# A change to a kernel

A Trainium2 kernel in raw Bass. Each change is traced through the code before it is run; then its result is given, and at the end why.

## The inputs

From the reference program:

~~~python
D_MODEL = 1024
BATCH = 1
SEQ = 512
DEPTH = 1
GLA_HEADS = 4
GLA_DK = 128
GLA_DV = 256
GLA_GATE_RANK = 16
GLA_GATE_NORM = 16.0
GLA_CHUNK = 64
SWA_HEADS = 16
SWA_KV_HEADS = 4
SWA_HEAD_DIM = 64
SWA_WINDOW = 128
SWA_BLOCK = 128
ROPE_THETA = 500000.0
ROPE_DIM = SWA_HEAD_DIM // 4
PEER_HEADS = 8
PEER_NKEYS = 128
PEER_EXPERTS = PEER_NKEYS * PEER_NKEYS
PEER_QDIM = 256
PEER_TOPK = 16
PEER_TOKEN_BLOCK = 128
NORM_EPS = 1e-6
GLA_KW = GLA_HEADS * GLA_DK
GLA_VW = GLA_HEADS * GLA_DV
SWA_QW = SWA_HEADS * SWA_HEAD_DIM
SWA_KVW = SWA_KV_HEADS * SWA_HEAD_DIM
IN_SPLITS = (GLA_KW, GLA_KW, GLA_VW, GLA_VW, GLA_GATE_RANK, SWA_QW, SWA_KVW, SWA_KVW, D_MODEL, D_MODEL)
IN_WIDTH = sum(IN_SPLITS)
IN_SPLIT_POINTS = tuple(int(v) for v in np.cumsum(IN_SPLITS)[:-1])
DEPTH_2 = 2
N_MIXERS = 2
GDN_K_HEADS = 8
GDN_V_HEADS = 16
GDN_HEAD_K = 128
GDN_HEAD_V = 128
GDN_CONV = 4
GDN_CHUNK = 64
GDN_QK = GDN_K_HEADS * GDN_HEAD_K
GDN_V = GDN_V_HEADS * GDN_HEAD_V
SC_CONV = 3
def setup_inputs(seed=0):
    out = dict(first_inputs(seed))
    for name, value in second_inputs(seed + 1).items():
        if name != "x":
            out[name + "_2"] = value
    return out
def setup_inputs(seed=0):
    import zlib
    import numpy as np
    out = dict(_drawn_inputs(seed))
    spreads = {}
    factors = {'gla_norm_g': 4.431,
     'q_norm_g': 8.0,
     'k_norm_g': 8.0,
     'attn_sinks': 8.0,
     'norm_ffn_g': 8.0}
    for name, (base, spread) in spreads.items():
        noise = np.random.default_rng([zlib.crc32(name.encode()), seed]).standard_normal(out[name].shape)
        drawn = base * np.exp(spread * noise) if base else spread * noise
        out[name] = __import__('jax').numpy.asarray(drawn.astype(out[name].dtype))
    for name, factor in factors.items():
        out[name] = (out[name] * factor).astype(out[name].dtype)
    return out
~~~

## The kernel

This version passes the check below. Parts that the changes do not touch are left out, as marked.

~~~python
from contextlib import ExitStack
import numpy as np
import concourse.bass as bass
from concourse import mybir
F32 = mybir.dt.float32
F32R = mybir.dt.float32r
U32 = mybir.dt.uint32
ALU = mybir.AluOpType
ACT = mybir.ActivationFunctionType
AX_X = mybir.AxisListType.X
P = 128
T = 512
NT = T // P
D = 1024
# ... lines 15 to 18 left out
GLA_H, GLA_DK, GLA_DV, GLA_R = 4, 128, 256, 16
GLA_COLS = 2 * GLA_DK + 2 * GLA_DV
SWA_H, SWA_KV, HD = 16, 4, 64
# ... lines 22 to 24 left out
PEER_H, PEER_K, NKEYS = 8, 16, 128
PEER_DENSE = 3
# ... lines 27 to 35 left out
def after(eng, sem, count):
    if not (isinstance(count, int) and count == 0):
        eng.wait_ge(sem, count)
# ... lines 39 to 55 left out
    def sb(self, name, shape, dt=F32):
        return self.ctx.enter_context(self.nc.sbuf_tensor(f"{self.tag}_{name}", shape, dt))
    def psum(self, name="ps"):
        return self.ctx.enter_context(self.nc.psum_tensor(f"{self.tag}_{name}", [P, 8, 512], F32))
    def sem(self, name):
        self.sems.append(self.nc.alloc_semaphore(f"{self.tag}_{name}"))
        return self.sems[-1]
# ... lines 63 to 70 left out
        ps = ph.psum()
        gain_in, x_in, squared, mean_ok, root_ok, rstd_ok, scaled, turned, hi_ok, lo_ok = (
            ph.sem(n) for n in ("gain_in", "x_in", "squared", "mean_ok", "root_ok", "rstd_ok", "scaled",
                                "turned", "hi_ok", "lo_ok"))
# ... lines 75 to 113 left out
def gla(nc, hh, hl, oa, ident, drams):
    w_dram, glr_dram, gk2_dram, bgk_dram, gain_dram, tri_dram, reset_dram = drams
    with Phase(nc, "gla") as ph:
# ... lines 117 to 151 left out
        ps = ph.psum()
# ... lines 153 to 165 left out
        NS = NCH - 1
# ... lines 167 to 170 left out
        with nc.Block() as block:
# ... lines 172 to 200 left out
                def split(h):
                    act.wait_ge(raw_in, 16 * (h + 1))
                    act.activation(wh[:], raw[:], ACT.Copy).then_inc(w_hi, 1)
# ... lines 204 to 245 left out
                def split(h):
                    dve.wait_ge(w_hi, h + 1)
                    dve.tensor_tensor(wl[:], raw[:], wh[:].bitcast(F32), ALU.subtract).then_inc(w_lo, 1)
# ... lines 249 to 323 left out
            def _(pe):
# ... lines 325 to 334 left out
                def step(h):
# ... lines 336 to 359 left out
                    for n in range(NT):
                        rows = slice(n * P, (n + 1) * P)
# ... lines 362 to 365 left out
                    for c in range(NS):
                        rows = slice((c % 2) * C, (c % 2 + 1) * C)
# ... lines 368 to 383 left out
def swa_heads(nc, hh, hl, qT, kT, v, ident, drams):
    w_dram, qg_dram, kg_dram, cos_dram, sin_dram = drams
    NH = GRP + 1
    with Phase(nc, "sh") as ph:
# ... lines 388 to 398 left out
        ps = ph.psum()
# ... lines 400 to 407 left out
        with nc.Block() as block:
# ... lines 409 to 422 left out
                def split(h):
                    act.wait_ge(raw_in, 16 * (h + 1))
                    if h >= 2:
                        act.wait_ge(proj, (h - 1) * NT)
                    act.activation(wh[h % 2][:], raw[:], ACT.Copy).then_inc(w_hi, 1)
# ... lines 428 to 485 left out
            def _(pe):
                def project(h):
                    pe.wait_ge(w_hi, h + 1)
                    pe.wait_ge(w_lo, h + 1)
                    for n in range(NT):
                        if h:
                            pe.wait_ge(pj_ok, (h - 1) * NT + n + 1)
                        rows = slice(n * P, (n + 1) * P)
# ... lines 494 to 507 left out
def swa_attend(nc, qT, kT, v, ob, ident, drams):
# ... lines 509 to 512 left out
    with Phase(nc, "swa") as ph:
# ... lines 514 to 518 left out
        ps = ph.psum()
# ... lines 520 to 524 left out
        with nc.Block() as block:
# ... lines 526 to 530 left out
            def _(act):
                def exps(u):
                    c = sight(u)
                    act.wait_ge(negm, u + 1)
                    for s in range(GRP):
                        last = act.activation(sc[:, u % SLOTS, s, c], sc[:, u % SLOTS, s, c], ACT.Exp,
                                              bias=nm[:, u, s:s + 1], accum_out=den[:, u, s:s + 1])
# ... lines 538 to 567 left out
            def _(dve):
# ... lines 569 to 593 left out
                for u in range(U):
# ... lines 595 to 600 left out
                    for odd in range(2):
                        rows = slice(odd * HD, (odd + 1) * HD)
# ... lines 603 to 608 left out
            def _(pe):
                def score(u):
# ... lines 611 to 614 left out
                    for s in range(GRP):
                        half = slice((s // 2) * HD, (s // 2 + 1) * HD)
# ... lines 617 to 646 left out
        ps = ph.psum()
# ... lines 648 to 662 left out
                def split(j, u):
                    act.wait_ge(raw_in[u], 16 * (j + 1))
                    after(act, gemm[u], 2 * j)
                    act.activation(wh[u][:], raw[u][:], ACT.Copy).then_inc(w_hi[u], 1)
# ... lines 667 to 680 left out
                def split(j, u):
                    dve.wait_ge(w_hi[u], j + 1)
                    dve.tensor_tensor(wl[u][:], raw[u][:], wh[u][:].bitcast(F32), ALU.subtract).then_inc(w_lo[u], 1)
# ... lines 684 to 711 left out
def out_projection(nc, tag, src, kt, w_dram, res_dram, x, store, post_gain=None):
    CB = 256
    NB = D // CB
    with Phase(nc, tag) as ph:
# ... lines 716 to 719 left out
        ps = ph.psum()
# ... lines 721 to 733 left out
        with nc.Block() as block:
# ... lines 735 to 757 left out
            def _(act):
# ... lines 759 to 765 left out
                for blk in range(NB):
# ... lines 767 to 770 left out
                    for q, part in enumerate(parts(blk)):
# ... lines 772 to 774 left out
                        act.activation(wh[blk % 2][:, part, :], raw[:, part, :], ACT.Copy).then_inc(done, 1)
# ... lines 776 to 790 left out
            def _(dve):
                def split(blk):
                    for q, part in enumerate(parts(blk)):
                        if part.stop == kt:
                            dve.wait_ge(w_hi, blk + 1)
                        else:
                            dve.wait_ge(first_hi, q + 1)
                        done = w_lo if part.stop == kt else first_lo
                        dve.tensor_tensor(wl[blk % 2][:, part, :], raw[:, part, :], wh[blk % 2][:, part, :].bitcast(F32),
                                          ALU.subtract).then_inc(done, 1)
# ... lines 801 to 804 left out
                for blk in range(NB):
                    for n in range(NT):
                        dve.wait_ge(gemm, blk * NT + n + 1)
                        cols = slice(blk * CB, (blk + 1) * CB)
                        bank = ps[:, blk % 2 * 4 + n, 0:CB]
                        if post_gain is None:
                            dve.tensor_tensor(x[:, n, cols], bank, x[:, n, cols], ALU.add).then_inc(x_ok, 1)
                        else:
                            dve.tensor_copy(x[:, n, cols], bank).then_inc(y_ok, 1)
                    if blk + 2 < NB:
                        split(blk + 2)
                if post_gain is not None:
# ... lines 817 to 819 left out
                    dve.tensor_scalar(ms[:], ss[:], 1.0 / D, EPS, ALU.mult, ALU.add).then_inc(ms_ok, 1)
# ... lines 821 to 833 left out
            def _(pe):
                read = y_ok if post_gain is not None else x_ok
                for blk in range(NB):
# ... lines 837 to 841 left out
                    for n in range(NT):
                        rows = slice(n * P, (n + 1) * P)
# ... lines 844 to 864 left out
    def sb(self, name, shape, dt=F32):
        at = self.here
        self.here += (int(np.prod(shape[1:])) * 4 + 31) // 32 * 32
        assert self.here <= self.end, name
        return self.nc.alloc_sbuf_tensor_at(f"{self.tag}_{name}", shape, dt, offset=at)
def peer(nc, hh, hl, x, ident, drams, g_dram, h_dram, load, store):
    pq_dram, keys_dram, iota_dram, u_dram, v_dram, urows_dram = drams
    vrows_dram = v_dram.rearrange("t p e d -> (t p e) d")
    K2 = PEER_K * PEER_K
# ... lines 874 to 885 stand in the diff
        uh = [split.sb(f"uh{i}", [P, KD, UB * P], F32R) for i in range(RING)]
        ul = [split.sb(f"ul{i}", [P, KD, UB * P], F32R) for i in range(RING)]
        split.again()
        gv = [split.sb(f"gv{i}", [P, D]) for i in range(GV)]
        acc = split.sb("acc", [P, D])
        hs = [ph.sb(f"hs{i}", [P, UB, TD]) for i in range(2)]
        iT, jT, gT = (ph.sb(n, [P, TD]) for n in ("iT", "jT", "gT"))
# ... lines 893 to 899 stand in the diff
        raw = area.sb("raw", [P, KD, 2 * P])
        wh = area.sb("wh", [P, KD, 2 * P], F32R)
# ... lines 902 to 913 left out
        part = area.sb("part", [P, 2, NT, PEER_K], U32)
# ... lines 915 to 922 left out
        urf, vrf, odd = (area.sb(n, [P, NS]) for n in ("urf", "vrf", "odd"))
        iu = area.sb("iu", [P, NS], U32)
# ... lines 925 to 933 stand in the diff
        vh = [area.sb(f"vh{i}", [P, UB, D], F32R) for i in range(2)]
        vl = [area.sb(f"vl{i}", [P, UB, D], F32R) for i in range(2)]
        hw = [area.sb(f"hw{i}", [P, UB, TD]) for i in range(2)]
# ... lines 937 to 942 stand in the diff
        (small_in, raw_in, w_hi, w_lo, qp_ok, qp_sb, scored, s0_ok, m1, x1, r1, m2, x2, idf_ok, cand_ok,
         cm1, cr1, cm2, cx, part_ok, partf_ok, eq_ok, hot_ok, pick_ok, sub_ok, ex_ok, den_ok, rden_ok, gate_ok,
# ... lines 945 to 957 stand in the diff
        def bank(n, p):
            return ps[:, 6 + n // 2, (n % 2) * 2 * NKEYS + p * NKEYS:(n % 2) * 2 * NKEYS + (p + 1) * NKEYS]
        def gate_loop(eng, body):
            for j in range((B_END - A_END) // BODY):
                body(j)
# ... lines 963 to 967 left out
        with nc.Block() as block:
            @block.sync
            def _(sp):
                def load_u(t, r, half):
                    sp.wait_ge(u_lo, t - 1)
                    sp.dma_start(u_raw[r % 2], u_dram[t]).then_inc(u_in[r % 2], 16)
                def keep_h(t, r):
                    sp.wait_ge(gelu_ok, UB * t + UB)
                    sp.dma_start(h_dram[t], flat(hs[r % 2][:])).then_inc(h_out[r % 2], 16)
                sp.dma_start(raw[:], pq_dram[0]).then_inc(raw_in, 16)
                for t in range(2):
                    sp.dma_start(u_raw[t], u_dram[t]).then_inc(u_in[t], 16)
# ... lines 980 to 998 stand in the diff
                    sp.dma_start(gate[r][:].rearrange("j g i t -> j g (i t)"),
# ... lines 1000 to 1024 stand in the diff
                sp.wait_ge(stored, 16 * NT)
            @block.scalar
            def _(act):
                def split_q(h):
                    act.wait_ge(raw_in, 16 * (h + 1))
                    act.activation(wh[:], raw[:], ACT.Copy).then_inc(w_hi, 1)
                def split_u(t, r, count):
                    act.wait_ge(u_in[r % 2], count)
                    if not (isinstance(t, int) and t < RING):
                        act.wait_ge(hid, t * UB - (RING - 1) * UB)
                    act.activation(uh[r % RING][:], u_raw[r % 2], ACT.Copy).then_inc(u_hi, 1)
                def gelu(t, r, e, count):
                    act.wait_ge(hid, t * UB + e + 1)
                    if e == 0 and not (isinstance(t, int) and t < 2):
# ... lines 1039 to 1045 stand in the diff
                for t in range(A_END):
                    h = t // 2
                    if h < PEER_H:
# ... lines 1049 to 1057 left out
                        else:
# ... lines 1059 to 1062 left out
                            for half in range(2):
                                last = act.activation(s0[:, 2 * half:2 * half + 2, :, :].rearrange("p a b c -> p (a b c)"),
                                                      ps[:, 6 + half, :], ACT.Copy)
                            last.then_inc(s0_ok, 1)
                            if h + 2 < PEER_H:
# ... lines 1068 to 1100 stand in the diff
                    if not (isinstance(t, int) and t < 2):
                        act.wait_ge(outp, t - 1)
                    act.activation(whi[r][:], hw[r][:], ACT.Copy).then_inc(wv_hi, 1)
# ... lines 1104 to 1113 stand in the diff
                act.activation(dots[:], dots[:], ACT.Gelu).then_inc(act_ok, 1)
                with act.Fori(1, NU // 2) as i:
                    for r in range(2):
                        low_v(i * 2 + r, r, i * 16 + 16)
            @block.gpsimd
            def _(pool):
                for h in range(PEER_H):
# ... lines 1121 to 1125 left out
                                       top[:, :, 1, :].unsqueeze(2).broadcast_to(grid), ALU.add).then_inc(cand_ok, 1)
                    pool.wait_ge(eq_ok, h + 1)
                    for p in range(2):
# ... lines 1129 to 1147 stand in the diff
                    if s >= GV:
# ... lines 1149 to 1173 stand in the diff
            @block.vector
            def _(dve):
                def low_u(t, r):
                    dve.wait_ge(u_hi, t + 1)
# ... lines 1178 to 1184 stand in the diff
                    dve.wait_ge(hot_ok, h + 1)
                    for p in range(2):
                        last = dve.tensor_reduce(nat[p][:, :, h * PEER_K:(h + 1) * PEER_K], hot[p][:], AX_X, ALU.add)
                    last.then_inc(pick_ok, 1)
                for h in range(PEER_H):
# ... lines 1190 to 1197 left out
                        last = dve.max_index(idx[:, n, p, 0:8], top[:, n, p, 0:8], s0[:, n, p, :])
                    last.then_inc(x1, 1)
# ... lines 1200 to 1206 stand in the diff
                    dve.wait_ge(r1, h + 1)
                    dve.tensor_copy(tick[:], iota[:, 0:1])
# ... lines 1209 to 1237 left out
                    dve.wait_ge(cm2, h + 1)
                    dve.tensor_copy(tick[:], iota[:, 0:1])
# ... lines 1240 to 1246 stand in the diff
                    dve.wait_ge(part_ok, h + 1)
                    dve.tensor_copy(partf[:], part[:]).then_inc(partf_ok, 1)
                    dve.wait_ge(partf_ok, h + 1)
                    dve.wait_ge(idf_ok, h + 1)
                    for p in range(2):
# ... lines 1252 to 1261 stand in the diff
                dve.reciprocal(rden[:], den[:]).then_inc(rden_ok, 1)
                dve.wait_ge(rden_ok, 1)
# ... lines 1264 to 1267 left out
                dve.scalar_tensor_tensor(urf[:], nat[0][:, ND, :], float(NKEYS), nat[1][:, ND, :], ALU.mult, ALU.add).then_inc(row_n, 1)
                dve.tensor_copy(iu[:], nat[0][:, ND, :]).then_inc(row_n, 1)
                dve.wait_ge(row_n, 2)
                dve.tensor_copy(urow[:], urf[:]).then_inc(rows_known, 1)
# ... lines 1272 to 1274 left out
                dve.tensor_copy(odd[:], iu[:]).then_inc(row_n, 1)
                dve.wait_ge(row_n, 5)
# ... lines 1277 to 1299 stand in the diff
                        for q in range(4):
                            after(dve, built[q], j * BODY + r)
                            for m in range(Q):
# ... lines 1303 to 1315 stand in the diff
                    dve.wait_ge(g_in[r], count)
                    w = hw[r][:].rearrange("p e (g t) -> p g e t", t=GT)
                    dve.tensor_tensor(w, w, gate[r][:], ALU.mult).then_inc(w_ok, 1)
                def low_v(t, r):
                    dve.wait_ge(wv_hi, t + 1)
                    dve.tensor_tensor(wlo[r][:], hw[r][:], whi[r][:].bitcast(F32), ALU.subtract).then_inc(wv_lo, 1)
# ... lines 1322 to 1345 stand in the diff
                for o in range(2 * ND):
                    n, cs = o // 2, slice((o % 2) * 512, (o % 2 + 1) * 512)
                    dve.wait_ge(fin, o + 1)
                    dve.tensor_tensor(x[:, n, cs], ps[:, (o + 4) % 8, :], x[:, n, cs], ALU.add).then_inc(added, 1)
            @block.tensor
            def _(pe):
# ... lines 1352 to 1369 left out
                def hidden(t, r, e):
                    if e == 0:
                        pe.wait_ge(u_hi, t + 1)
                        pe.wait_ge(u_lo, t + 1)
                    if not (isinstance(t, int) and t < 2):
                        pe.wait_ge(gelu_ok, t * UB + (e + 1 - 2 * UB))
                    cs = slice(e * P, (e + 1) * P)
                    for k in range(KD):
                        last = mm3(pe, ps[:, 2 * (r % 2) + e, 0:TD], (uh[r % RING][:, k, cs], ul[r % RING][:, k, cs]),
                                   (hh[:, k, 0:TD], hl[:, k, 0:TD]), k == 0, k == KD - 1)
                    last.then_inc(hid, 1)
# ... lines 1381 to 1387 stand in the diff
                            last = pe.transpose(ps[:, 4 + k // 4, k % 4 * P:(k % 4 + 1) * P], gu[0][:, k * P:(k + 1) * P], ident[:])
                        last.then_inc(xs_tr, 1)
# ... lines 1390 to 1392 left out
                pe.wait_ge(pick_ok, PEER_H)
                pe.wait_ge(xs_ok, 2)
                pe.wait_ge(s0_ok, PEER_H)
# ... lines 1396 to 1399 left out
                def body(j):
                    for r in range(BODY):
                        t = j * BODY + (A_END + r)
# ... lines 1403 to 1409 stand in the diff
                                for m in range(Q):
                                    last = pe.matmul(ps[:, 4 + q, m * P:(m + 1) * P], second[q][:, m, :], first[q][:, m, :],
                                                     start=True, stop=True)
                                last.then_inc(built[q], 1)
# ... lines 1414 to 1417 left out
                pe.wait_ge(staged, GROUPS)
                def weighed(i):
                    for r in range(2):
# ... lines 1421 to 1423 left out
                        pe.wait_ge(wv_hi, t + 1)
                        pe.wait_ge(wv_lo, t + 1)
                        pe.wait_ge(v_hi, t + 1)
                        pe.wait_ge(v_lo, t + 1)
                        for o in range(2 * ND):
                            if begin and o == 4:
                                pe.wait_ge(gelu_ok, UB * NU)
                            n, cs = o // 2, slice((o % 2) * 512, (o % 2 + 1) * 512)
                            rows = slice(n * P, (n + 1) * P)
# ... lines 1433 to 1435 left out
                            if end:
                                last.then_inc(fin, 1)
                        if not end:
                            last.then_inc(outp, 1)
                pair_loop(pe, weighed)
GDN_F = 640
GDN_QK, GDN_KD, GDN_VB, GDN_AT = (slice(a, b) for a, b in ((0, 256), (256, 384), (384, 512), (512, 640)))
def gdn_front(nc, hh, hl, ident, gcols, rows_dram, sd_dram, ad_dram, ud_dram, gz_dram, pk_dram, drams):
    w_dram, ba_dram, conv_dram, alog_dram, dt_dram, reset_dram, mask_dram = drams
    KH, NV, NB = GDN_KH, 2 * GDN_KH, 3 * GDN_KH
    with Phase(nc, "gf") as ph:
# ... lines 1447 to 1463 left out
        area = ph.sb("area", [P, 2 * C * C + 1536])
        small = ph.sb("small", [P, 4])
        sdrow = ph.sb("sdrow", [P, NCH])
        cols = ph.sb("cols", [P, 5, KH, NCH])
# ... lines 1468 to 1470 left out
        ps = ph.psum()
# ... lines 1472 to 1486 left out
        (small_in, ba_in, ba_hi, ba_lo, logits, row_v, row_a, rows_out, r_in, turned, cols_ok, w_hi, w_lo, proj, tap0, tap,
         silu_ok, sq_ok, ss_mm, ssq_ok, kk_ok, ktr_ok, dif, dd_ok, e_ok, ke_ok, qe_ok, kd_ok, ssk_ok, vtr_ok, vb_ok, zeroed,
         ones_ok, at_in, bt_in, rt_in, rho_v, rho_a, rho_mm, rr_ok, scaled, elim, u_out, row_v2, conv_in, w_lo0, z_sb) = (
            ph.sem(n) for n in ("small_in ba_in ba_hi ba_lo logits row_v row_a rows_out r_in turned cols_ok w_hi w_lo proj tap0 "
# ... lines 1491 to 1493 left out
        w_in, g_in, kqp_out, ke_out, qe_out, kd_out, vb_out, gz_out = (
            [ph.sem(f"{n}{u}") for u in range(2)] for n in "w_in g_in kqp_out ke_out qe_out kd_out vb_out gz_out".split())
# ... lines 1496 to 1508 left out
        with nc.Block() as block:
# ... lines 1510 to 1614 left out
            def _(act):
# ... lines 1616 to 1635 left out
                def first_tap(it):
# ... lines 1637 to 1644 left out
                    for g in range(2):
                        act.activation(cs[b][:, g, :], ps[:, 2 * b + g, :], ACT.Copy,
                                       scale=conv[:, h, 2 * v + g, 3:4]).then_inc(tap0, 1)
# ... lines 1648 to 1893 left out
def gdn_back(nc, ot, ident, gcols, sd_dram, ud_dram, gz_dram, pk_dram, gain_dram):
    KH, NR, STEPS, B = GDN_KH, 6, GDN_KH // 2, 4
    with Phase(nc, "gb") as ph:
# ... lines 1897 to 1909 left out
        ps = ph.psum()
# ... lines 1911 to 1917 left out
        NS, LAST = NCH - 1, STEPS * NCH
        full = [P, NCH, P]
        BO, BT = 4, (5, 6)
        rows = (slice(0, C), slice(C, P))
# ... lines 1922 to 1952 left out
                def load_u(l, g):
                    u, i, h = (g // B) % 2, g % NCH, head(l, g)
                    if g >= 2 * B:
                        sp.wait_ge(t_ok[l], g - B)
                    else:
                        sp.wait_ge(zeroed, 2 * u + l + 1)
                    for a in range(2):
                        sp.dma_start(ub[u][l][rows[a], :, a * C:(a + 1) * C],
                                     ud_dram[a, h, i:i + B].rearrange("i c t -> c i t")).then_inc(ub_in[u][l], 16)
# ... lines 1962 to 2231 left out
        acc = [ph.sb(f"acc{i}", [P, T]) for i in range(3)]
# ... lines 2233 to 2235 left out
        ps = ph.psum()
# ... lines 2237 to 2251 left out
                def split(j, i):
                    act.wait_ge(raw_in[i], 16 * (j + 1))
                    after(act, gemm[i], 2 * j)
                    act.activation(wh[i][:], raw[i][:], ACT.Copy).then_inc(w_hi[i], 1)
# ... lines 2256 to 2273 left out
                def split(j, i):
                    dve.wait_ge(w_hi[i], j + 1)
                    dve.tensor_tensor(wl[i][:], raw[i][:], wh[i][:].bitcast(F32), ALU.subtract).then_inc(w_lo[i], 1)
# ... lines 2277 to 2337 left out
    g_dram = nc.dram_tensor("gate_scratch", (PEER_DENSE * P // 64, NKEYS, NKEYS, 64), F32, kind="Internal").ap()
    h_dram = nc.dram_tensor("hidden_scratch", (NKEYS // 2, P, 2 * PEER_DENSE * P), F32, kind="Internal").ap()
    with ExitStack() as top:
        def sb(name, shape, dt=F32, ctx=top):
            return ctx.enter_context(nc.sbuf_tensor(name, shape, dt))
# ... lines 2343 to 2351 left out
        with nc.sbuf_tensor("x_in", [P, NT, D], F32) as x:
# ... lines 2353 to 2384 left out
    gq, gk, gv, gr, glr, sq, sk, sv, ga, gb = splits[:10]
# ... lines 2386 to 2414 left out
    a["iota"] = np.tile(ar(NKEYS, dtype=np.float32), (P, 1))
# ... lines 2416 to 2456 left out
~~~

## The check

Each version is built for the chip and then run in the instruction-level simulator with its race detector on. The run must end, and the outputs must be finite and agree with the reference within bounds. A version can fail by a data race, a semaphore race, a deadlock, NaN or inf, wrong values, a read of memory that it has not written, or a refusal by the build. The simulator fills memory that was never written with NaN and refuses most reads of bytes that still belong to an earlier tile. The race detector takes semaphore waits and drains, with what follows from them, as order. Queue order serves between TensorE's matmuls and transposes, except in the row-tile case below; on another engine it does not order a compute instruction's write after an earlier compute instruction's read, whatever the distance. It also counts as data races, when nothing orders them, two engines on one PSUM bank and 32-partition quadrant, reads included; two matmuls from different row tiles of one tiling mode into one bank and quadrant; and two Pool instructions in which different Q7 cores both read or both write the same 16 partitions, the cores being counted from each operand's start partition. A wait on an engine's compute instruction covers its earlier compute instructions. Most reads of SBUF or PSUM bytes last written under another tensor's name are refused, padding included.

## Change 1, to the kernel above

~~~diff
--- before.py
+++ after.py
@@ -874,12 +874,21 @@
     LOW = -3.4e38
     UB, RING, Q, GT, PER = 2, 3, 4, 64, 16
     ND, TD = PEER_DENSE, PEER_DENSE * P
-    NS, GU, GV, EACH = PEER_H * PEER_K, 3, 8, 3
+    NS, GU, GV, EACH, AHEAD, DRAWN = PEER_H * PEER_K, 3, 8, 3, 2, 2
     rest = slice(TD, T)
     NU = NKEYS // UB
-    A_END, B_END = 20, 20 + TD // PER
+    A_END, B_END = 22, 22 + TD // PER
     BODY = 8
-    POOLED = (1, 2, 1, 2)
+    EARLY = (B_END - A_END) * EACH
+    PARTS = 4
+    def u_slot(s):
+        return s % GU if s < EARLY else (s - EARLY) % (GU + 2)
+    def u_turn(s):
+        return sum(u_slot(b) == u_slot(s) for b in range(s))
+    def u_last(s):
+        return max((b + 1 for b in range(s) if u_slot(b) == u_slot(s)), default=0)
+    def upto(s, steps, i):
+        return -(-s * i // steps)
     with Phase(nc, "pe") as ph:
         u_raw = [flat(x[:])[:, i * 2048:(i + 1) * 2048].rearrange("p (k c) -> p k c", k=KD) for i in range(2)]
         split = Arena(nc, ph, 48 * 1024, "split")
@@ -893,7 +902,8 @@
         gu = [ph.sb(f"gu{i}", [P, D]) for i in range(GU)]
         xs = ph.sb("xs", [P, D])
         urow, vrow = (ph.sb(n, [P, NS], U32) for n in ("urow", "vrow"))
-        dots, gs, wts = (ph.sb(n, [P, NS]) for n in ("dots", "gs", "wts"))
+        dots, gs = (ph.sb(n, [P, NS]) for n in ("dots", "gs"))
+        gap = ph.sb("gap", [P, 2, DRAWN, NKEYS])
         area = Arena(nc, ph, 80 * 1024 + 768, "arena")
         iota = area.sb("iota", [P, NKEYS])
         area.keep()
@@ -925,9 +935,6 @@
         area.again()
         first = [area.sb(f"first{u}", [P, Q, NKEYS]) for u in range(4)]
         second = [area.sb(f"second{u}", [P, Q, NKEYS]) for u in range(4)]
-        turn = area.sb("turn", [P, 4])
-        zero = area.sb("zero", [P, PER])
-        cols = area.sb("cols", [P, PER])
         stage = [area.sb(f"stage{i}", [P, NKEYS, GT]) for i in range(2)]
         area.again()
         v_raw = [area.sb(f"v_raw{i}", [P, UB, D]) for i in range(2)]
@@ -937,6 +944,7 @@
         gate = [area.sb(f"gate{i}", [P, TD // GT, UB, GT]) for i in range(2)]
         whi = [area.sb(f"whi{i}", [P, UB, TD], F32R) for i in range(2)]
         wlo = [area.sb(f"wlo{i}", [P, UB, TD], F32R) for i in range(2)]
+        gu += [area.sb(f"gu{GU + i}", [P, D]) for i in range(2)]
         ps = ph.psum()
         names = ("small_in raw_in w_hi w_lo qp_ok qp_sb scored s0_ok m1 x1 r1 m2 x2 idf_ok cand_ok "
                  "cm1 cr1 cm2 cx part_ok partf_ok eq_ok hot_ok pick_ok sub_ok ex_ok den_ok rden_ok gate_ok turned out_ok").split()
@@ -945,13 +953,13 @@
          turned, out_ok) = (ph.sem(n) for n in names)
         u_in, h_out, keys_in, g_out, h_in, g_in, v_in = (
             [ph.sem(f"{n}{i}") for i in range(2)] for n in "u_in h_out keys_in g_out h_in g_in v_in".split())
-        rows_ok, pooled, built = ([ph.sem(f"{n}{i}") for i in range(4)] for n in "rows_ok pooled built".split())
-        (u_hi, u_lo, hid, gelu_ok, zero_ok, cols_ok, staged, x_in, w_ok, wv_hi, wv_lo, v_hi, v_lo, outp, fin, added,
-         stored) = (ph.sem(n) for n in ("u_hi u_lo hid gelu_ok zero_ok cols_ok staged x_in w_ok wv_hi wv_lo v_hi "
+        rows_ok, drawn, built = ([ph.sem(f"{n}{i}") for i in range(4)] for n in "rows_ok drawn built".split())
+        (u_hi, u_lo, hid, gelu_ok, gap_ok, staged, x_in, w_ok, wv_hi, wv_lo, v_hi, v_lo, outp, fin, added,
+         stored) = (ph.sem(n) for n in ("u_hi u_lo hid gelu_ok gap_ok staged x_in w_ok wv_hi wv_lo v_hi "
                                         "v_lo outp fin added stored").split())
         (xsum_ok, xs_tr, xs_ok, row_n, rows_known, dot_ok, act_ok, wts_ok, acc_ok) = (
             ph.sem(n) for n in "xsum_ok xs_tr xs_ok row_n rows_known dot_ok act_ok wts_ok acc_ok".split())
-        gu_in, gv_in = ([ph.sem(f"{n}{i}") for i in range(m)] for n, m in (("gu_in", GU), ("gv_in", GV)))
+        gu_in, gv_in = ([ph.sem(f"{n}{i}") for i in range(m)] for n, m in (("gu_in", GU + 2), ("gv_in", GV)))
         pairs = [(n, p) for n in range(NT) for p in range(2)]
         grid = [P, NT, PEER_K, PEER_K]
         GROUPS = TD // Q
@@ -980,19 +988,26 @@
                 sp.dma_start(keys[0][:], keys_dram[0]).then_inc(keys_in[0], 16)
                 sp.dma_start(keys[1][:], keys_dram[1]).then_inc(keys_in[1], 16)
                 sp.dma_start(iota[:], iota_dram).then_inc(small_in, 16)
-                for t in range(2, 5):
+                def keep_g(n, part):
+                    if part == 0:
+                        sp.wait_ge(staged, (n + 1) * (GT // Q))
+                    rows = slice(part * NKEYS // PARTS, (part + 1) * NKEYS // PARTS)
+                    sp.dma_start(g_dram[n][:, rows, :], stage[n % 2][:, rows, :]).then_inc(g_out[n % 2], 16)
+                def keep_some(r):
+                    n = r // 4 - 1
+                    for part in ((0, 1), (2,), (3,), ())[r % 4] if n >= 0 else ():
+                        keep_g(n, part)
+                for t in range(2, 2 + AHEAD):
                     load_u(t, t, t // 2)
                 for t in range(A_END):
-                    load_u(t + 5, t + 5, (t + 5) // 2)
+                    load_u(t + 2 + AHEAD, t + 2 + AHEAD, 0)
                     keep_h(t, t)
                 def body(j):
                     for r in range(BODY):
                         t = j * BODY + (A_END + r)
-                        load_u(t + 5, r + 5, 0)
-                        keep_h(t, r)
-                        if r % 4 == 3:
-                            sp.wait_ge(staged, j * (BODY * Q) + (r + 1) * Q)
-                            sp.dma_start(g_dram[j * 2 + r // 4], stage[r // 4][:]).then_inc(g_out[r // 4], 16)
+                        load_u(t + 2 + AHEAD, t + 2 + AHEAD, 0)
+                        keep_some(t - A_END)
+                        keep_h(t, t)
                 gate_loop(sp, body)
                 def load_v(t, r, half):
                     sp.dma_start(flat(hw[r][:]), h_dram[t]).then_inc(h_in[r], 16)
@@ -1000,25 +1015,31 @@
                                  g_dram[:, :, bass.ds(t * UB, UB), :].rearrange("g j i t -> j g (i t)")).then_inc(g_in[r], 16)
                     sp.dma_start(v_raw[r][:], v_dram[t]).then_inc(v_in[r], 16)
                 for t in range(B_END, NU):
-                    if t + 5 < NU:
-                        load_u(t + 5, t + 5, 0)
-                    if t == B_END + 3:
+                    if t + 2 + AHEAD < NU:
+                        load_u(t + 2 + AHEAD, t + 2 + AHEAD, 0)
+                    if t < B_END + 4:
+                        keep_some(t - A_END)
+                    if t == B_END + 4:
                         for i in range(2):
-                            sp.wait_ge(g_out[i], 16 * (TD // GT // 2))
-                            sp.wait_ge(h_out[i], 16)
-                        load_v(0, 0, 0)
-                        load_v(1, 1, 0)
+                            sp.wait_ge(g_out[i], 16 * PARTS * (TD // GT // 2))
+                            sp.wait_ge(h_out[i], 32)
+                    if t in (NU - 7, NU - 6):
+                        load_v(t - NU + 7, t - NU + 7, 0)
                     keep_h(t, t)
-                sp.wait_ge(u_lo, NU)
-                sp.dma_start(x[:], load.rearrange("(n p) d -> p n d", p=P)).then_inc(x_in, 16)
+                    if t >= NU - 2:
+                        sp.wait_ge(wv_lo, t - NU + 3)
+                        sp.wait_ge(v_lo, t - NU + 3)
+                        load_v(t - NU + 4, t - NU + 2, 0)
                 for i in range(2):
                     sp.wait_ge(h_out[i], 16 * NU // 2)
-                with sp.Fori(1, NU // 2) as i:
+                with sp.Fori(2, NU // 2) as i:
                     for r in range(2):
                         t = i * 2 + r
                         sp.wait_ge(wv_lo, t - 1)
                         sp.wait_ge(v_lo, t - 1)
                         load_v(t, r, i)
+                sp.wait_ge(u_lo, NU)
+                sp.dma_start(x[:], load.rearrange("(n p) d -> p n d", p=P)).then_inc(x_in, 16)
                 for m, n in enumerate([ND] + list(range(ND))):
                     sp.wait_ge(added, 2 * m + 1)
                     sp.dma_start(store[n * P:(n + 1) * P, :], x[:, n, :]).then_inc(stored, 16)
@@ -1039,7 +1060,7 @@
                         act.wait_ge(h_out[r % 2], count)
                     act.activation(hs[r % 2][:, e, :], ps[:, 2 * (r % 2) + e, 0:TD], ACT.Gelu).then_inc(gelu_ok, 1)
                 split_q(0)
-                for t in range(3):
+                for t in range(AHEAD):
                     split_u(t, t, 16 * (t // 2 + 1))
                 act.wait_ge(w_lo, 1)
                 act.dma_start(raw[:], pq_dram[1]).then_inc(raw_in, 16)
@@ -1068,33 +1089,53 @@
                                 act.wait_ge(w_lo, h + 2)
                                 act.dma_start(raw[:], pq_dram[h + 2]).then_inc(raw_in, 16)
                                 act.dma_start(keys[h % 2][:], keys_dram[h + 2]).then_inc(keys_in[h % 2], 16)
+                    split_u(t + AHEAD, t + AHEAD, 16 * ((t + AHEAD) // 2 + 1))
                     for e in range(UB):
                         gelu(t, t, e, 16 * (t // 2))
-                    split_u(t + 3, t + 3, 16 * ((t + 3) // 2 + 1))
-                    if t == A_END - 2:
+                    if t == 2 * PEER_H + 2:
+                        act.wait_ge(xs_tr, 1)
+                        for half in range(2):
+                            act.activation(xs[:, half * 512:(half + 1) * 512], ps[:, 4 + half, :], ACT.Copy).then_inc(xs_ok, 1)
                         act.wait_ge(sub_ok, 1)
                         act.activation(ex[:].rearrange("p h n k -> p (h n k)"), sub[:].rearrange("p h n k -> p (h n k)"),
                                        ACT.Exp).then_inc(ex_ok, 1)
-                act.wait_ge(xs_tr, 1)
-                for half in range(2):
-                    act.activation(xs[:, half * 512:(half + 1) * 512], ps[:, 4 + half, :], ACT.Copy).then_inc(xs_ok, 1)
                 for i, dst in enumerate((iT, jT, gT)):
                     act.wait_ge(turned, i + 1)
                     act.activation(dst[:], ps[:, 4 + i, 0:TD], ACT.Copy).then_inc(out_ok, 1)
+                def draw(it, e):
+                    if it == B_END - A_END:
+                        return
+                    if e:
+                        act.wait_ge(drawn[1], it + 1)
+                    elif it:
+                        act.wait_ge(drawn[3], it)
+                    for b in range(2):
+                        for m in range(DRAWN):
+                            tok = it * PER + (2 * e + b) * Q + m
+                            last = act.activation(gap[:, b, m, :], iota[:], ACT.Square, scale=-1.0, bias=jT[:, tok:tok + 1])
+                    last.then_inc(gap_ok, 1)
+                    act.wait_ge(gap_ok, 2 * it + e + 1)
+                    for b in range(2):
+                        act.activation(second[2 * e + b][:, 0:DRAWN, :], gap[:, b, :, :], ACT.Relu, scale=-1.0,
+                                       bias=iota[:, 1:2]).then_inc(drawn[2 * e + b], 1)
+                act.wait_ge(out_ok, 2)
+                act.wait_ge(rows_known, 2)
+                for e in range(UB):
+                    draw(0, e)
                 def body(j):
                     for r in range(BODY):
-                        t = j * BODY + (A_END + r)
+                        t, it = j * BODY + (A_END + r), j * BODY + r
+                        split_u(t + AHEAD, t + AHEAD, 16 * ((t + AHEAD) // 2 + 1))
                         for e in range(UB):
                             gelu(t, t, e, 16 * (t // 2))
-                            if e == UB - 1:
-                                split_u(t + 3, t + 3, 16 * ((t + 3) // 2 + 1))
                             for q in range(2 * e, 2 * e + 2):
                                 if r % 4 == 0 and q == 0:
-                                    after(act, g_out[r // 4], j * 16)
-                                act.wait_ge(built[q], j * BODY + r + 1)
+                                    after(act, g_out[r // 4], j * 16 * PARTS)
+                                act.wait_ge(built[q], it + 1)
                                 at = (r % 4) * PER + q * Q
                                 act.activation(stage[r // 4][:, :, at:at + Q],
                                                ps[:, 4 + q, :].rearrange("p (m i) -> p i m", m=Q), ACT.Copy).then_inc(staged, 1)
+                            draw(it + 1, e)
                 gate_loop(act, body)
                 def low_v(t, r, count):
                     act.wait_ge(w_ok, t + 1)
@@ -1104,10 +1145,10 @@
                     act.wait_ge(v_in[r], count)
                     act.activation(vh[r][:], v_raw[r][:], ACT.Copy).then_inc(v_hi, 1)
                 for t in range(B_END, NU):
+                    if t + AHEAD < NU:
+                        split_u(t + AHEAD, t + AHEAD, 16 * ((t + AHEAD) // 2 + 1))
                     for e in range(UB):
                         gelu(t, t, e, 16 * (t // 2))
-                    if t + 3 < NU:
-                        split_u(t + 3, t + 3, 16 * ((t + 3) // 2 + 1))
                     if t in (NU - 3, NU - 2):
                         low_v(t - NU + 3, t - NU + 3, 16)
                 act.wait_ge(dot_ok, NS)
@@ -1129,19 +1170,16 @@
                         last = pool.tensor_tensor(hot[p][:], hot[p][:], idf[:, :, p, :].unsqueeze(2).broadcast_to(grid),
                                                   ALU.mult)
                     last.then_inc(hot_ok, 1)
-                pool.wait_ge(out_ok, 3)
-                pool.memset(zero[:], 0.0).then_inc(zero_ok, 1)
-                pool.wait_ge(zero_ok, 1)
                 def fetch_u(s):
-                    if s >= NS:
-                        return
                     if s == 0:
                         pool.wait_ge(rows_known, 2)
                         pool.wait_ge(xs_tr, 1)
-                    if s >= GU:
-                        pool.wait_ge(dot_ok, s - GU + 1)
-                    pool.indirect_dma_start(gu[s % GU][:], None, urows_dram, bass.IndirectOffsetOnAxis(urow[:, s:s + 1], 0)).then_inc(
-                        gu_in[s % GU], 16)
+                    if u_last(s):
+                        pool.wait_ge(dot_ok, u_last(s))
+                    elif s >= GU:
+                        pool.wait_ge(g_out[1], 16 * PARTS * (TD // GT // 2))
+                    pool.indirect_dma_start(gu[u_slot(s)][:], None, urows_dram, bass.IndirectOffsetOnAxis(urow[:, s:s + 1], 0)).then_inc(
+                        gu_in[u_slot(s)], 16)
                 def fetch_v(s):
                     if s == 0:
                         pool.wait_ge(hid, UB * NU)
@@ -1149,25 +1187,7 @@
                         pool.wait_ge(acc_ok, s - GV + 1)
                     pool.indirect_dma_start(gv[s % GV][:], None, vrows_dram, bass.IndirectOffsetOnAxis(vrow[:, s:s + 1], 0)).then_inc(
                         gv_in[s % GV], 16)
-                for s in range(GU):
-                    fetch_u(s)
-                def body(j):
-                    for r in range(BODY):
-                        it = j * BODY + r
-                        after(pool, pooled[3], it)
-                        pool.tensor_tensor(cols[:], jT[:, it * PER:(it + 1) * PER], zero[:], ALU.add).then_inc(cols_ok, 1)
-                        pool.wait_ge(cols_ok, it + 1)
-                        for q in range(4):
-                            after(pool, built[q], it)
-                            pool.tensor_tensor(turn[:, q:q + 1], zero[:, 0:1], zero[:, 0:1], ALU.add)
-                            for m in range(POOLED[q]):
-                                last = pool.tensor_scalar(second[q][:, m, :], iota[:], cols[:, q * Q + m:q * Q + m + 1], None,
-                                                          ALU.is_equal)
-                            last.then_inc(pooled[q], 1)
-                            if q:
-                                fetch_u(GU + it * EACH + q - 1)
-                gate_loop(pool, body)
-                for s in range(GU + (B_END - A_END) * EACH, NS):
+                for s in range(NS):
                     fetch_u(s)
                 for s in range(NS):
                     fetch_v(s)
@@ -1178,7 +1198,7 @@
                     dve.tensor_tensor(ul[r % RING][:], u_raw[r % 2], uh[r % RING][:].bitcast(F32), ALU.subtract).then_inc(u_lo, 1)
                 dve.wait_ge(w_hi, 1)
                 dve.tensor_tensor(wl[:], raw[:], wh[:].bitcast(F32), ALU.subtract).then_inc(w_lo, 1)
-                for t in range(3):
+                for t in range(AHEAD):
                     low_u(t, t)
                 dve.wait_ge(small_in, 16)
                 def pick(h):
@@ -1200,7 +1220,7 @@
                     for n, p in pairs:
                         last = dve.match_replace(s1[:, n, p, :], top[:, n, p, 0:8], s0[:, n, p, :], LOW)
                     last.then_inc(r1, 1)
-                    low_u(2 * h + 3, 2 * h + 3)
+                    low_u(2 * h + 2, 2 * h + 2)
                     if h == 1:
                         dve.tensor_tensor(gu[0][:].rearrange("p (k c) -> p k c", k=KD), hh[:, :, rest].bitcast(F32), hl[:, :, rest].bitcast(F32),
                                           ALU.add).then_inc(xsum_ok, 1)
@@ -1240,7 +1260,7 @@
                     for n in range(NT):
                         last = dve.max_index(pos[:, n, 8:16], best[:, h, n, 8:16], cand1[:, n, :])
                     last.then_inc(cx, 1)
-                    low_u(2 * h + 4, 2 * h + 4)
+                    low_u(2 * h + 3, 2 * h + 3)
                     dve.wait_ge(cx, h + 1)
                     dve.tensor_scalar(part[:, 0, :, :], pos[:], 4, None, ALU.logical_shift_right)
                     dve.tensor_scalar(part[:, 1, :, :], pos[:], 15, None, ALU.bitwise_and).then_inc(part_ok, 1)
@@ -1252,10 +1272,11 @@
                         last = dve.tensor_tensor(hot[p][:], partf[:, p, :, :].unsqueeze(3).broadcast_to(grid),
                                                  iota[:, 0:PEER_K].unsqueeze(1).unsqueeze(1).broadcast_to(grid), ALU.is_equal)
                     last.then_inc(eq_ok, 1)
-                low_u(2 * PEER_H + 3, 2 * PEER_H + 3)
+                low_u(2 * PEER_H + 2, 2 * PEER_H + 2)
                 every = [P, PEER_H, NT, PEER_K]
                 dve.tensor_tensor(sub[:], best[:], best[:, :, :, 0:1].broadcast_to(every), ALU.subtract).then_inc(sub_ok, 1)
                 pick(PEER_H - 1)
+                low_u(2 * PEER_H + 3, 2 * PEER_H + 3)
                 dve.wait_ge(ex_ok, 1)
                 dve.tensor_reduce(den[:], ex[:], AX_X, ALU.add).then_inc(den_ok, 1)
                 dve.wait_ge(den_ok, 1)
@@ -1277,23 +1298,22 @@
                 dve.scalar_tensor_tensor(vrf[:], odd[:], 1.0 - NKEYS, vrf[:], ALU.mult, ALU.add).then_inc(row_n, 1)
                 dve.wait_ge(row_n, 6)
                 dve.tensor_copy(vrow[:], vrf[:]).then_inc(rows_known, 1)
-                for t in range(2 * PEER_H + 4, A_END + 3):
+                for t in range(2 * PEER_H + 4, A_END + AHEAD):
                     low_u(t, t)
                 dve.wait_ge(xs_ok, 2)
                 dve.wait_ge(out_ok, 3)
                 def dot(s):
-                    if s >= NS:
-                        return
-                    dve.wait_ge(gu_in[s % GU], 16 * (s // GU) + 16)
-                    dve.scalar_tensor_tensor(gu[s % GU][:], gu[s % GU][:], 1.0, xs[:], ALU.mult, ALU.mult,
+                    row = gu[u_slot(s)][:]
+                    dve.wait_ge(gu_in[u_slot(s)], 16 * u_turn(s) + 16)
+                    dve.scalar_tensor_tensor(row, row, 1.0, xs[:], ALU.mult, ALU.mult,
                                              accum_out=dots[:, s:s + 1]).then_inc(dot_ok, 1)
                 def gather(s):
                     dve.wait_ge(gv_in[s % GV], 16 * (s // GV) + 16)
                     if s == 0:
-                        dve.tensor_scalar(acc[:], gv[0][:], wts[:, 0:1], None, ALU.mult).then_inc(acc_ok, 1)
+                        dve.tensor_scalar(acc[:], gv[0][:], gs[:, 0:1], None, ALU.mult).then_inc(acc_ok, 1)
                     else:
                         dve.wait_ge(acc_ok, s)
-                        dve.scalar_tensor_tensor(acc[:], gv[s % GV][:], wts[:, s:s + 1], acc[:], ALU.mult, ALU.add).then_inc(acc_ok, 1)
+                        dve.scalar_tensor_tensor(acc[:], gv[s % GV][:], gs[:, s:s + 1], acc[:], ALU.mult, ALU.add).then_inc(acc_ok, 1)
                 def body(j):
                     for r in range(BODY):
                         t = j * BODY + (A_END + r)
@@ -1303,13 +1323,13 @@
                                 tok = j * (BODY * PER) + (r * PER + q * Q + m)
                                 last = dve.tensor_scalar(first[q][:, m, :], iota[:], iT[:, tok:tok + 1],
                                                          gT[:, tok:tok + 1], ALU.is_equal, ALU.mult)
-                                if m >= POOLED[q]:
+                                if m >= DRAWN:
                                     last = dve.tensor_scalar(second[q][:, m, :], iota[:], jT[:, tok:tok + 1], None,
                                                              ALU.is_equal)
                             last.then_inc(rows_ok[q], 1)
                             if q:
                                 dot((t - A_END) * EACH + q - 1)
-                        low_u(t + 3, t + 3)
+                        low_u(t + AHEAD, t + AHEAD)
                 gate_loop(dve, body)
                 def weigh(t, r, count):
                     dve.wait_ge(h_in[r], count)
@@ -1322,24 +1342,24 @@
                     dve.wait_ge(v_hi, t + 1)
                     dve.tensor_tensor(vl[r][:], v_raw[r][:], vh[r][:].bitcast(F32), ALU.subtract).then_inc(v_lo, 1)
                 for t in range(B_END, NU):
-                    if t + 3 < NU:
-                        low_u(t + 3, t + 3)
-                    for s in range(EACH):
-                        dot((t - A_END) * EACH + s)
-                for t in range(2):
-                    weigh(t, t, 16)
-                for t in range(2):
-                    low_v(t, t)
+                    if t + AHEAD < NU:
+                        low_u(t + AHEAD, t + AHEAD)
+                    if t in (NU - 4, NU - 3):
+                        weigh(t - NU + 4, t - NU + 4, 16)
+                    if t in (NU - 2, NU - 1):
+                        low_v(t - NU + 2, t - NU + 2)
+                    for s in range(upto(NS - EARLY, NU - B_END, t - B_END), upto(NS - EARLY, NU - B_END, t - B_END + 1)):
+                        dot(EARLY + s)
                 dve.wait_ge(act_ok, 1)
-                dve.tensor_tensor(wts[:], dots[:], gs[:], ALU.mult).then_inc(wts_ok, 1)
+                dve.tensor_tensor(gs[:], dots[:], gs[:], ALU.mult).then_inc(wts_ok, 1)
                 dve.wait_ge(wts_ok, 1)
-                for s in range(2 * 2):
-                    gather(s)
                 for t in range(2, NU):
+                    turns = list(range(upto(NS, NU - 2, t - 2), upto(NS, NU - 2, t - 1)))
                     weigh(t, t % 2, t // 2 * 16 + 16)
-                    gather(2 * t)
+                    gather(turns[0])
                     low_v(t, t % 2)
-                    gather(2 * t + 1)
+                    for s in turns[1:]:
+                        gather(s)
                 dve.wait_ge(x_in, 16)
                 dve.wait_ge(acc_ok, NS)
                 dve.tensor_tensor(x[:, ND, :], acc[:], x[:, ND, :], ALU.add).then_inc(added, 1)
@@ -1381,7 +1401,7 @@
                 for t in range(A_END):
                     if t < 2 * PEER_H:
                         (score if t % 2 else project)(t // 2)
-                    if t == A_END - 2:
+                    if t == 2 * PEER_H + 1:
                         pe.wait_ge(xsum_ok, 1)
                         pe.wait_ge(qp_sb, PEER_H)
                         for k in range(KD):
@@ -1403,7 +1423,7 @@
                         for e in range(UB):
                             hidden(t, t, e)
                             for q in range(2 * e, 2 * e + 2):
-                                pe.wait_ge(pooled[q], j * BODY + r + 1)
+                                pe.wait_ge(drawn[q], j * BODY + r + 1)
                                 pe.wait_ge(rows_ok[q], j * BODY + r + 1)
                                 if r or not (isinstance(j, int) and j == 0):
                                     pe.wait_ge(staged, j * (4 * BODY) + (4 * r + q - 3))
~~~

### Trace

**Step 1. The diff, hunk by hunk.**
- Constants: `AHEAD, DRAWN = 2, 2` added, A_END 20→22, new `EARLY`, `PARTS`, `u_slot`, `u_turn`, `u_last`, `upto`; POOLED gone.
- Allocations: `wts` gone, `gap` added, `turn`, `zero`, `cols` gone, `gu` grows by two tiles in the last area layout.
- Semaphores: `drawn`, `gap_ok` replace `pooled`, `zero_ok`, `cols_ok`; `gu_in` has five.
- SP: stage stores cut in four parts (`keep_g`, `keep_some`), u loads at t+4, `load_v` for 0 and 1 moved later, for 2 and 3 earlier, x load moved last.
- ACT: u split at t+2 before gelu, xs copies and Exp at t == 18, `draw` makes one-hot rows in `second`.
- Pool: row drawing removed; `fetch_u` runs straight through 0..127 with new waits.
- DVE: `low_u` shifted, dots after B_END spread by `upto`, `gs` overwritten in place, gathers spread.
- PE: transposes of gu[0] at t == 17, waits `drawn` in place of `pooled`.

**Step 2. Constants.** TD = 384, PER = 16, so the gate loop has 24 trips: A_END = 22, B_END = 46. EARLY = 72, NS = 128, NU = 64. `u_slot(s)` is s % 3 below 72 and (s − 72) % 5 from there on.

**Step 3. Do the two new gu tiles fit, and on whose bytes?** After iota (512 bytes), v_raw, vh and vl take 6 × 8192 = 49152, and hw, gate, whi and wlo take 8 × 3072 = 24576. With gu3 and gu4 (8192) the end is 512 + 73728 + 8192 = 82432, under 82688. In the earlier layout first and second take 16384, stage[0] ends at 512 + 49152 and stage[1] at 512 + 81920. So both tiles lie inside stage[1] alone. The wait on `g_out[1]` is on the right buffer: n = 1, 3, 5 with four parts each is 12 × 16 = 192, the value `16 * PARTS * (TD // GT // 2)`. The space and the race are closed by that line.

**Step 4. Does `draw` make the right rows, in order?** Square with scale −1 and bias j gives (j − i)², and Relu of 1 − that is 1 only at i = j; `iota[:, 1:2]` supplies 1. The Relu follows `act.wait_ge(gap_ok, 2 * it + e + 1)`. Rewriting gap waits `drawn[1]` or `drawn[3]`, which cover the Relu reads. `draw(it + 1, e)` comes after `built[q] >= it + 1` for both its q, so second is free. DVE writes only m ≥ 2, behind its own `built` wait. This holds.

**Step 5. Does the shorter u pipeline move in phase A?** ACT at t splits t+2 after `hid >= 2t`, that is, hidden t−1 done, which frees the ring slot. SP `load_u(t + 4)` waits `u_lo >= t + 3`, met by low_u(t+2). At ACT t = 18, `xs_tr` comes from PE t = 17, and `sub_ok` follows DVE low_u(18), split by ACT at t = 16. DVE's low_u(19) was split at t = 17. No cycle appears here.

**Step 6. Middle trip of the gate loop.** At it = 8 ACT waits `g_out[0] >= 64`: n = 0 was stored by SP at r = 4 (two parts), 5 and 6. SP at r = 6, t = 28, loads u 32 after `u_lo >= 31`, which is low_u(30) at DVE's t = 28. DVE at that trip needs `built` of it = 5 at most plus rows fetched into slots 0..2, whose only waits are `dot_ok`. This moves.

**Step 7. First trip after B_END: can row 75 arrive in time?** DVE leaves the gate loop with low_u(47) done, so u_lo = 48. At t = 46 it runs low_u(48), giving u_lo = 49. Then `upto(56, 18, 0)` = 0 and `upto(56, 18, 1)` = ceil(56/18) = 4, so it runs dots 72, 73, 74, 75 before it can reach t = 47.

Dot 75: `u_slot(75)` = 3, and the wait is `gu_in[3] >= 16`. Pool's fetch_u(75) has `u_last(75)` = 0, so it takes `pool.wait_ge(g_out[1], 16 * PARTS * (TD // GT // 2))`, i.e. 192. Fetches 72, 73 and 74 wait `dot_ok` 70, 71 and 72, which are met.

Who brings `g_out[1]` to 192? Group n = 5 is stored by `keep_some(r)` with r = 24, 25, 26: parts 0 and 1 at t = 46, part 2 at t = 47, part 3 at t = 48. After t = 46 the count is (4 + 4 + 2) × 16 = 160.

SP at t = 46: `load_u(50)` waits `u_lo >= 49`, met by low_u(48). It stores parts 0 and 1, and keep_h(46) waits `gelu_ok >= 94`, which ACT and PE supply because u 46 is long split. SP at t = 47: the first line is `load_u(t + 2 + AHEAD, ...)`, so `load_u(51)` and its `sp.wait_ge(u_lo, t - 1)` asks for 50. The fiftieth increment is low_u(49), which is DVE's t = 47.

So the ring is: DVE at dot 75 waits gu_in[3]; Pool at fetch 75 waits g_out[1] = 192; SP at t = 47 waits u_lo = 50 in front of parts 2 and 3; low_u(49) stands behind dot 75 on DVE.

**Step 8. Is there a way round?** Could another queue store part 2, or another site raise u_lo? `keep_g` is called only from SP's `keep_some`. All low_u calls sum in order: 0..1, the phase-A pairs up to 17, then 18, 19, 20..23, 24..47, then 48 at t = 46. None makes 49 earlier. Every loop involved is a Python loop with integer indices, and all three engines of the ring take their queues in order, the waits being on the sequencer. The ring holds on every schedule.

**Step 9. Remaining places.** load_v(0) and load_v(1) at t = 57 and 58 stand behind the waits on both g_out and h_out ≥ 32 at t = 50, so the scratch rows are written and stage is drained. The in-place `gs` is waited on by `wts_ok` before gathers read it. No other fault shows; these come after the stop anyway.

**Step 10. Weighing.** Space, aliasing and the one-hot arithmetic close. The certain fault is the cycle of step 7: row 75 needs the whole of stage[1] stored, and the last two parts are queued behind a u load that needs DVE to have gone past row 75. It is met at t = 46/47, with no earlier race found. The forecast is that the run stops with DVE, Pool and SP waiting on each other.

Verdict before the run: it deadlocks (chance of passing: 3 in 100).

### Result

The version deadlocked.

~~~text
DeadlockException: Deadlock detected!
simulate(): machine quiescent with 17 timeline(s) still parked — deadlock:
  core 0 I-13449: parked on SemWait { wait: SyncWait { sync_type: semaphore, id: 159, ant_name: Some("pe_u_lo"), wait_mode: sem_ge_imm, wait_value: Some(50), wait_reg: None }, receive_overhead_ns: 12 }
  core 0 I-4604: parked on SemWait { wait: SyncWait { sync_type: semaphore, id: 159, ant_name: Some("pe_u_lo"), wait_mode: sem_ge_imm, wait_value: Some(50), wait_reg: None }, receive_overhead_ns: 0 }
  core 0 I-5842: parked on SemWait { wait: SyncWait { sync_type: semaphore, id: 133, ant_name: Some("pe_u_in1"), wait_mode: sem_ge_imm, wait_value: Some(416), wait_reg: None }, receive_overhead_ns: 4 }
  core 0 I-6351: parked on SemWait { wait: SyncWait { sync_type: semaphore, id: 139, ant_name: Some("pe_g_out1"), wait_mode: sem_ge_imm, wait_value: Some(192), wait_reg: None }, receive_overhead_ns: 8 }
  core 0 I-8732: parked on SemWait { wait: SyncWait { sync_type: semaphore, id: 186, ant_name: Some("pe_gu_in3"), wait_mode: sem_ge_imm, wait_value: Some(16), wait_reg: None }, receive_overhead_ns: 7 }
[cut]
~~~

## Trying a fix

Step 7 found this ring. `pe_u_lo` at 50 is SP's `load_u(51)`, `pe_g_out1` at 192 is Pool's fetch 75, and `pe_gu_in3` at 16 is DVE's dot 75. Parts 2 and 3 of group 5 must be queued before `load_u(51)`. The printed message is cut.

~~~diff
--- before.py
+++ after.py
@@ -1018,6 +1018,7 @@
                     if t + 2 + AHEAD < NU:
                         load_u(t + 2 + AHEAD, t + 2 + AHEAD, 0)
-                    if t < B_END + 4:
-                        keep_some(t - A_END)
+                    if t == B_END:
+                        for r in range(4):
+                            keep_some(t - A_END + r)
                     if t == B_END + 4:
                         for i in range(2):
~~~

At t = 46, `load_u(50)` needs u_lo 49, which low_u(48) gives before dots 72 to 75. All four parts then follow on staged 96, so `g_out[1]` reaches 192 with no further DVE work. The part count and the later waits stay the same. Rows 76 on and the `load_v` calls at t = 57, 58, 62 and 63 trace without a ring. The risk left is a race or wrong value in the tail, which the first run never reached. Chance of passing: 85 in 100.

The patched version passed the check.

The patched version passes, so the ring is gone and no second fault hid behind it in the simulator; it was not run on a chip. The patch cures the fault and keeps the five slots. It gives up spreading group 5's four stores over t = 46 to 48. "must be queued before" is too strong: starting the tail's `dot` calls at t = 48, after `low_u(50)`, would also break the ring.

## Why change 1 failed

The rule comes from the code and the message: queues that run in order stop for good when their waits form a cycle. Before the change `fetch_u` itself held no wait on a store: it waited only `dot_ok` once it had begun, and each group was stored whole inside the gate loop. A chip would hang too: the Trainium skill's "Debugging Trainium Hangs" page names unsatisfiable semaphore waits as a cause. On the chip this is not run.

The trace in hindsight. The forecast was right, and step 7 decided it; its numbers agree with the code and with the printed waits. Step 8's list of `low_u` calls closes the way round. Step 3's byte sums and step 6's 64 recount as stated. The patched version leaves slots 3 and 4 over stage[1] and the same wait on `g_out[1]`, and passes, so what steps 3 and 4 say of space, aliasing and the `draw` order stands in the simulator. Some steps did lean on left-out lines: step 3 on what the arena's `again` and `keep` do, step 5 on the rest of phase A, and step 7's `keep_h(46)` on PE's calls of `hidden` after its gate loop. The try's statement that the tail traces without a ring leans on those left-out calls too. The waits and stores of the ring itself are all printed.

To carry over. When a change adds buffers that wait for another queue's store, find the first consumer of the new buffers and check that everything queued ahead of that store can finish without work placed behind that consumer.
